# A change to a kernel

A Trainium2 kernel in raw Bass. Each change is traced through the code before it is run; then its result is given, and at the end why.

## The inputs

From the reference program:

~~~python
D_MODEL = 1024
BATCH = 1
SEQ = 512
DEPTH = 2
GRID_W = 64
N_MEM = 256
HEAD_DIM = 64
N_BRANCH = 4
BRANCH_WIDTH = D_MODEL // N_BRANCH
IN_WIDTH = 9 * BRANCH_WIDTH
RET_HEADS = BRANCH_WIDTH // HEAD_DIM
RET_CHUNK = 128
ROPE_THETA = 10000.0
POOL_WINDOWS = (2, 4, 8, 16)
POOL_GROUPS = len(POOL_WINDOWS)
POOL_GROUP_DIM = BRANCH_WIDTH // POOL_GROUPS
NA_HEADS = BRANCH_WIDTH // HEAD_DIM
NA_WIN_ROWS = 8
NA_WIN_COLS = 16
NA_QBLOCK_COLS = 16
NA_KBLOCK_COLS = 2 * NA_QBLOCK_COLS
MEM_HEADS = BRANCH_WIDTH // HEAD_DIM
FF_HIDDEN = -(-8 * D_MODEL // (3 * 256)) * 256
NEG_INF = -1e30
EPS = 1e-6
MEM_LEN = 256
NORM_EPS = 1e-6
BLOCK = 128
SWA_HEADS = 8
SWA_KV_HEADS = 2
SWA_WINDOW = 128
MLA_HEADS = 8
MLA_Q_RANK = 384
MLA_KV_RANK = 256
MLA_NOPE_DIM = 64
MLA_ROPE_DIM = 32
MLA_V_DIM = 64
A_Q = SWA_HEADS * HEAD_DIM
A_KV = SWA_KV_HEADS * HEAD_DIM
EVEN_IN = A_Q + 2 * A_KV + MLA_Q_RANK + MLA_KV_RANK + MLA_ROPE_DIM
DIL_HEADS = D_MODEL // HEAD_DIM
X_HEADS = 4
def setup_inputs(seed=0):
    out = dict(first_inputs(seed))
    for name, value in second_inputs(seed + 1).items():
        if name != "x":
            out[name + "_2"] = value
    return out
def setup_inputs(seed=0):
    import zlib
    import numpy as np
    out = dict(_drawn_inputs(seed))
    spreads = {}
    factors = {'norm_mem_g': 8.0,
     'ret_norm_g': 6.57,
     'pool_scale': 4.115,
     'na_q_norm_g': 8.0,
     'na_k_norm_g': 8.0,
     'na_rpb': 8.0,
     'mem_q_norm_g': 8.0,
     'mem_k_norm_g': 8.0,
     'norm_ffn_g': 2.91,
     'l0_mix_norm_2': 8.0,
     'l0_sinks_2': 64.0,
     'l0_q_norm_2': 8.0,
     'l0_kv_norm_2': 8.0,
     'l0_x_norm_2': 8.0,
     'l0_mem_norm_2': 8.0,
     'l0_ffn_norm_2': 8.0,
     'l1_mix_norm_2': 8.0,
     'l1_x_norm_2': 8.0,
     'l1_mem_norm_2': 8.0,
     'l1_ffn_norm_2': 25.116,
     'final_norm_2': 7.848}
    for name, (base, spread) in spreads.items():
        noise = np.random.default_rng([zlib.crc32(name.encode()), seed]).standard_normal(out[name].shape)
        drawn = base * np.exp(spread * noise) if base else spread * noise
        out[name] = __import__('jax').numpy.asarray(drawn.astype(out[name].dtype))
    for name, factor in factors.items():
        out[name] = (out[name] * factor).astype(out[name].dtype)
    return out
~~~

## The kernel

This version passes the check below. Parts that the changes do not touch are left out, as marked.

~~~python
from contextlib import ExitStack, contextmanager
import numpy as np
import concourse.bass as bass
from concourse import mybir
F32 = mybir.dt.float32
F32R = mybir.dt.float32r
I32 = mybir.dt.int32
ACT = mybir.ActivationFunctionType
ALU = mybir.AluOpType
AX_X = mybir.AxisListType.X
P = 128
D = 1024
S = 512
MEM = 256
HD = 64
KT = D // P
# ... lines 17 to 25 left out
DELTA = S + MAX_REACH
EPS = 1e-6
NEG = -1e30
THETA = 10000.0
RW, RA, RD = 4, 4, 2
# ... lines 31 to 33 left out
    at = 0
# ... lines 35 to 70 left out
    def take(self, name):
        i = self.n.get(name, 0)
        self.n[name] = i + 1
        return i
    def at(self, name, i):
        return i + 1 + CREDIT.get(name, 0) + self.loop.get(SAME.get(name, name), 0)
    def last(self, name):
        return self.at(name, self.n.get(name, 0) - 1)
# ... lines 79 to 102 left out
        self.ins, self.order = ins, order
    def then_inc(self, sem, by):
        self.ins.then_inc(sem, by)
        self.order.last, self.order.item = sem, None
        self.order.count(sem)
    def release(self, pa_done, i):
        self.ins.then_inc(pa_done[i % RA], 1)
        self.order.last, self.order.item = pa_done[i % RA], i
class InOrder:
    def __init__(self, eng, counts, nc):
        self.eng, self.counts, self.last, self.item = eng, counts, None, None
# ... lines 114 to 129 left out
    def tensor_tensor(self, *args):
        self.wait()
        return Signalled(self.vector.tensor_tensor(*args), self)
# ... lines 133 to 135 left out
    def scalar_tensor_tensor(self, *args):
        self.wait()
        return Signalled(self.vector.scalar_tensor_tensor(*args), self)
# ... lines 139 to 153 left out
class Phase:
    def __init__(self, kind, pairs, out, params=None, layer=0):
        self.kind, self.pairs, self.out, self.params, self.layer = kind, pairs, out, params or {}, layer
        self.blocks = ((0, 2), (1,), (3,)) if kind in ("dil", "mla") else ((0, 1), (2, 3))
        self.tiles = [(j, blocks) for blocks in self.blocks for j in range(2)]
    def rows(self, j):
# ... lines 160 to 164 left out
    def q_slot(self, p, j):
        if self.kind == "na":
            return 2 + p % 2
        return 2 * ((p + 1) % 2) + j if self.kind == "mla" else p % 2
    def k_slot(self, p, j):
        if self.kind == "mla":
            return 2 * ((p + 1) % 2) + j
        if self.kind == "na":
            return 2 + p % 2
        return p if self.kind == "mem" else p % 2
    def key_tiles(self, i):
        if self.kind in ("dil", "mla"):
# ... lines 177 to 180 left out
    def parts(self, blocks):
        at = 0
# ... lines 183 to 186 left out
    def width(self, blocks):
# ... lines 188 to 190 left out
    def values(self, vbuf, p, j, kt):
# ... lines 192 to 197 left out
        elif self.kind == "mem":
            a = 1024 + kt * 256 + p * P + HD * j
        else:
# ... lines 201 to 207 stand in the diff
CROSS_BESIDE = ([[("Cq", 2)], [("Cq", 3)]],
                [[("K", 1), ("Cq", 2)], [("V", 0), ("V", 1)], [("Cq", 3)], [("K", 2)], [("V", 2), ("V", 3)], [("K", 3)]])
def cross_steps(layer):
    units, beside = 2 * CROSS.pairs, CROSS_BESIDE[layer]
# ... lines 212 to 226 left out
def before_front(mem, na, l):
    turn = [(mem, 0, "Tr")] if l == 0 else []
    return [(mem, 0, "Cq"), (mem, 1, "Cq"), (na, 0, "Cq"), (mem, 0, "Nq"), (mem, 1, "Nq"),
            (mem, 0, "Km"), (mem, 0, "Vm"), *turn, (mem, 1, "Vm"), (mem, 0, "Nk"), (mem, 1, "Km")]
def front(mem, na):
# ... lines 232 to 241 stand in the diff
        [(RET, 1, "Tv"), (RET, 1, "Cp"), (RET, 2, "X"), (RET, 3, "D")],
    ]
    return one_run((mem, na), beside)
def second(swa, mla):
    beside = [
# ... lines 247 to 271 stand in the diff
            for what in "SN":
                for one in (s, s + 1):
                    yield (what, *tiles[one])
        for one in beside[s // 2]:
            yield ("piece", *one)
        for what, behind in (("T", 2), ("O", 4)):
# ... lines 278 to 283 stand in the diff
NA_FIRST = tuple(int(np.clip(c * QB - 8, 0, GRID_W - KB)) for c in range(GRID_W // QB))
NA_TILES = tuple((f // GC, f // GC + QB // GC) for f in NA_FIRST)
def by_column_group(ap):
    return ap.rearrange("p (r g c) -> p g r c", r=ROWS, c=GC)
def schedule(ph):
    n = len(ph.tiles)
    total = ph.pairs * n
    for s in range(0, total + 4, 2):
# ... lines 292 to 301 left out
        else:
            yield "piece", ph, (s - total) // 2, "Begin"
        for what, behind in (("T", 2), ("O", 4)):
# ... lines 305 to 310 stand in the diff
        def sb(name, shape, dt=F32):
            return ctx.enter_context(nc.sbuf_tensor(name, shape, dt))
        def sem(name):
            return ctx.enter_context(nc.semaphore(name))
        x = sb("x_res", [P, KT, S])
        h_hi, h_lo = sb("h_hi", [P, KT, S], F32R), sb("h_lo", [P, KT, S], F32R)
        with nc.sbuf_tensor("b_hi", [P, KT, S], F32R) as b_hi, nc.sbuf_tensor("b_lo", [P, KT, S], F32R) as b_lo:
# ... lines 318 to 320 left out
        w_hi, w_lo = sb("w_hi", [P, RW, 1024], F32R), sb("w_lo", [P, RW, 1024], F32R)
# ... lines 322 to 325 left out
        rx = sb("rx", [P, S])
        pair2 = sb("pair2", [P, 2, S])
        qs = sb("qs", [P, 2, S])
# ... lines 329 to 332 left out
        qbuf, kbuf = qk[:, 0:4], qk[:, 4:8]
        vbuf = sb("vbuf", [P, 2048])
        work = sb("work", [P, 8, S])
# ... lines 336 to 343 stand in the diff
        lg = sb("lg", [P, 5, 8])
        rm_cols = sb("rm_cols", [P, 2, MT])
# ... lines 346 to 349 left out
        band, band_keys, band_values = mrg[:, 5, 0:2 * P], mrg[:, 6], mrg[:, 7]
# ... lines 351 to 361 left out
        rooted_turns = sq
# ... lines 363 to 366 left out
        turned = work[:, 7]
# ... lines 368 to 378 left out
        pa = [ctx.enter_context(nc.psum_tensor(f"pa{i}", [P, S], F32)) for i in range(RA)]
        pd = [ctx.enter_context(nc.psum_tensor(f"pd{i}", [P, S], F32)) for i in range(RD)]
# ... lines 381 to 384 left out
        wsplit = sem("wsplit")
        cdone = sem("cdone")
        const_in, mats_in = sem("const_in"), sem("mats_in")
# ... lines 388 to 391 left out
        pa_full = sem("pa_full")
        pa_done = [sem(f"pa_done{b}") for b in range(RA)]
# ... lines 394 to 399 stand in the diff
        n_full = sem("n_full")
        pv_done = sem("pv_done")
# ... lines 402 to 414 left out
        ang_full, trig_full = sem("ang_full"), sem("trig_full")
# ... lines 416 to 424 left out
        ac, dc = sem("ac"), sem("dc")
# ... lines 426 to 430 left out
        def wait_read(eng, n, i):
            b, count = n.bank(i)
            eng.wait_ge(pa_done[b], count)
# ... lines 434 to 436 left out
        def _(sp):
            sp.dma_start(par[:], dram["par"]).then_inc(const_in, 16)
            def load(at, row):
                if at >= RR:
                    sp.wait_ge(wsplit, at - RR + 1)
                sp.dma_start(raw[:, at % RR], dram["w"][row]).then_inc(loaded[at % RR], 16)
            def load_halves(at, row, half):
                sp.wait_ge(wsplit, at - RR + 1)
                part = dram["w"][row:row + 2, :, 512 * half:512 * half + 512].rearrange("a p n -> p a n")
                sp.dma_start(raw[:, at % RR].rearrange("p (a n) -> p a n", a=2), part).then_inc(loaded[at % RR], 16)
# ... lines 447 to 451 left out
            def straight(first, last, ahead):
                if first % RR:
                    load(first, first + ahead)
                    first += 1
                if last % RR:
                    straight(first, last - 1, ahead)
                    return load(last - 1, last - 1 + ahead)
                with sp.Fori(first // RR, last // RR) as i:
                    for j in range(RR):
                        sp.wait_ge(wsplit, (i - 1) * RR + j + 1)
                        sp.dma_start(raw[:, j], dram["w"][bass.ds(i * RR + j + ahead, 1)].rearrange("a p n -> (a p) n"))\
                          .then_inc(loaded[j], 16)
            load(0, FRONT[0])
            for k in range(KT):
                if k == KT // 2:
# ... lines 467 to 473 stand in the diff
                begin = l * (LAYER - missing)
                for k, row in enumerate(FRONT):
                    if l or k >= RR:
                        load_any(begin + k, l * LAYER, row)
                    if l == 0 and k == RR:
                        sp.dma_start(rope[:, 0:2], dram["rope1"]).then_inc(rope_in, 16)
# ... lines 480 to 483 left out
            ahead = 2 * missing + 3
# ... lines 485 to 492 left out
        def _(pool):
            def split(i, j, first):
                pool.wait_ge(loaded[j % RR], (i * (RW // RR) + j // RR + 1) * 16)
                if not first:
                    pool.wait_ge(cdone, (i - 1) * RW + j + 1)
# ... lines 498 to 503 left out
                for at in range(0, 1024, 256):
                    part = slice(at, at + 256)
# ... lines 506 to 518 left out
        def _(pe):
# ... lines 520 to 529 left out
            def bank_a():
                i = n.take("pa_done")
                wait_read(pe, n, i - RA)
                return pa[i % RA]
            def bank_d():
                i = n.take("pd_done")
                pe.wait_ge(pd_done, n.free("pd_done", i, RD))
                return pd[i % RD]
# ... lines 538 to 558 left out
            def linear(bank, src=H, k_n=KT, k_0=0, width=S, slot=None, w_0=0, hold=None, waits=None):
                s = next_chunk() if slot is None else slot
                split, n.late_split = n.late_split, None
                inside, n.inside = n.inside, []
                starts = n.n["cdone"] == 1
                own = waits
                def waits(k):
                    if inside and k in ((3, 5) if k_n == KT else (1, 3)):
                        turn = inside.pop(0)
                        if turn:
                            turn()
                    if starts:
                        wait_first_chunk(k)
                    if split:
                        pe.wait_ge(split_full, split - (k_n - 1 - k))
                    elif own:
                        own(k)
                ins = products(bank[:, 0:width], [w_tile(s, w_0 + k) for k in range(k_n)],
                               [act_tile(src, k_0 + k) for k in range(k_n)], hold=hold, waits=waits)
                assert not inside
                if split and not starts:
                    n.sum_up()
                return ins
# ... lines 582 to 606 left out
            def row_tiles(at, k_n, first=False, last=False):
                bank, slot, k_0, w_0 = at
# ... lines 609 to 637 left out
            def stream_norm(final=False):
# ... lines 639 to 643 left out
                def sum_up():
# ... lines 645 to 647 left out
                    mm(bank[:, :], ones, pair2[:, last % 2], start=False, stop=True).then_inc(acc_used, 1)
                if final:
# ... lines 650 to 674 stand in the diff
                        pe.wait_ge(split_full, n.last("split_full"))
                    linear(bank, MN, width=MEM).then_inc(cdone, 1)
                elif what == "Vm":
                    values_of_memory(p, MN)
                elif what == "Tr":
# ... lines 680 to 686 stand in the diff
                    if ph.kind == "dil":
                        begin_tile(next_chunk(), KT - 1, 3 if p else KT - 1)
# ... lines 689 to 691 left out
                elif what in ("Cp", "Z"):
                    linear(bank_a()).then_inc(cdone, 1)
                elif what == "Cv":
                    linear(bank_a()).then_inc(cdone, 1)
# ... lines 696 to 698 left out
                elif what == "Kx":
                    bank = bank_a()
                    if p == 0:
                        pe.wait_ge(mem2_back, 32)
                    linear(bank, EARLY, width=MEM).then_inc(cdone, 1)
# ... lines 704 to 713 stand in the diff
                    k_n = 3 if what == "Q" else 2
                    bank = bank_a()
                    pe.wait_ge(latent_sq_full, 5 if what == "Q" else 2)
# ... lines 717 to 719 left out
                    ins.then_inc(pa_full, 1)
# ... lines 721 to 727 left out
                elif what == "U":
                    if p == 0:
                        pe.wait_ge(split_full, n.latents["NV"])
# ... lines 731 to 733 left out
                    for i in (2 * p, 2 * p + 1):
# ... lines 735 to 740 left out
                        if i < ST - 1:
                            n.take("pa_full")
                            ins.then_inc(pa_full, 1)
                        else:
                            ins.then_inc(cdone, 1)
                elif what == "A":
                    if p % 2 == 0:
                        n.half_slot = next_chunk()
                    if p == 0:
# ... lines 750 to 761 stand in the diff
                    if (ph.kind, p, what) in (("mem", 1, "Nk"), ("na", 0, "Nq")):
                        bank = bank_a()
# ... lines 764 to 766 left out
                elif what == "Tv":
                    wait_read(pe, n, n.vt_item)
                    for first, last in ((0, 4), (4, 7)) if ph.kind == "na" else ((0, 4),):
# ... lines 770 to 775 left out
                        ins.then_inc(pa_full, 1)
                elif what in ("Cg", "L"):
                    linear(bank_a()).then_inc(cdone, 1)
                elif what == "Cm":
# ... lines 780 to 790 stand in the diff
            def attend(ph):
                for what in ph.pieces():
                    piece(ph, 0, what)
                run(schedule(ph))
            def run(steps):
                base, asked, two = {}, [], []
                for what, ph, p, a in steps:
# ... lines 798 to 801 left out
                    parts = list(ph.parts(blocks))
                    if what == "S":
                        if a == 0:
                            if (ph.kind, p) in n.ready:
                                pe.wait_ge(qk_full, n.at("qk_full", n.ready.pop((ph.kind, p))))
# ... lines 807 to 813 left out
                        one = []
# ... lines 815 to 1040 left out
            def first_memory_root():
# ... lines 1042 to 1046 left out
                ins.then_inc(pa_full, 1)
            for k in range(KT):
                prepared()
            for l in range(2):
# ... lines 1051 to 1053 left out
                mem, na = Phase("mem", 2, 6), Phase("na", 2, 4)
                for k, one in enumerate(before_front(mem, na, l)):
                    if l == 0 and k == 2:
                        pe.wait_ge(mats_in, 16)
# ... lines 1058 to 1064 left out
                gates()
                residual((m_hi, m_lo), prepare=True, each=True)
# ... lines 1067 to 1076 stand in the diff
            piece(swa, 0, "Tv")
            run(second(swa, mla))
            def half_residual():
# ... lines 1080 to 1083 left out
                for c in range(4):
                    s = next_chunk() if c else None
                    for m in range(2):
                        ins = linear(bank_d(), B, 4, 4, slot=s, w_0=4 * m) if c else end_tile()
                        if m == 0:
                            n.take("pd_full")
                            ins.then_inc(pd_full, 1)
# ... lines 1091 to 1111 left out
        def _(act):
# ... lines 1113 to 1115 left out
            def chain(ins):
                ins.then_inc(ac, 1)
                act.wait_ge(ac, n.at("ac", n.take("ac")))
# ... lines 1119 to 1129 left out
            def take_a(out, fn=ACT.Copy, by_chunk=True, view=None, **kw):
                if by_chunk:
                    n.take("cdone")
                i = full_a(by_chunk)
                src = pa[i % RA][:, :] if view is None else view(pa[i % RA])
                f(out, src, fn, **kw).release(pa_done, i)
                return i
# ... lines 1137 to 1153 left out
            def exact_root(out, i, width=S, kept=mean, size=D):
# ... lines 1155 to 1159 left out
                f(out, out, ACT.Exp, scale=-0.5).then_inc(rs_full, 1)
            def root_and_square(r, r2, mean_square, scale, **kw):
# ... lines 1162 to 1164 left out
                return f(r2, r, ACT.Square, scale=1.0 if not kw else (0.5 * scale) ** 0.5).then_inc(rs_full, 1)
# ... lines 1166 to 1171 left out
            def prepare(m, name=None):
# ... lines 1173 to 1177 left out
                f(pair2[:, i % 2], x[:, m], ACT.Square).then_inc(sx_full, 1)
            def log_and_exp():
                nc.scalar.preload_act_table_set("natural_log_exp_and_others")
            def wait_late():
                act.wait_ge(late, n.at("late", n.take("late")))
# ... lines 1183 to 1196 stand in the diff
                    act.wait_ge(qk_full, n.at("qk_full", n.rooted[-3]))
                g = n.take("root")
# ... lines 1199 to 1201 left out
            def not_here():
                n.take("cdone")
                return n.take("pa_done")
            def values_of_memory(c, out, wide, which, first=0):
# ... lines 1206 to 1211 left out
                for k in range(MT):
                    at = first + wide * k + P * (c - 1)
                    ins = f(out[:, at:at + 2 * P], pa[i % RA][:, 2 * P * k:2 * P * k + 2 * P], ACT.Copy,
                            scale=rm_cols[:, which, k:k + 1])
# ... lines 1216 to 1233 stand in the diff
                    values_of_memory(p, vbuf, 2 * P, 0, first=1024)
                elif what == "Tr":
# ... lines 1236 to 1270 left out
                elif what == "Tv":
                    at = (p % 2) * 1024
                    take_a(vbuf[:, at:at + 512], by_chunk=False)
                    take_a(vbuf[:, at + 512:at + 896], by_chunk=False, view=lambda b: b[:, 0:384])
# ... lines 1275 to 1282 stand in the diff
                        load(kbuf[HD:96, k], kbuf[HD:96, 0], kr_full)
                elif what in ("Qs", "Vs"):
                    for k, m in enumerate(range(3) if what == "Qs" else range(3, 5)):
                        wait_read(act, n, n.latents[m])
# ... lines 1287 to 1292 left out
                elif what == "U":
                    if p:
                        n.take("cdone")
                    for i in (2 * p, 2 * p + 1):
                        at = vbuf[:, i * 512:i * 512 + 512]
                        k = full_a(i == ST - 1)
                        f(at, pa[k % RA][:, :], ACT.Copy).release(pa_done, k)
                elif what == "A":
# ... lines 1301 to 1311 stand in the diff
                    f(kbuf[0:HD, ph.k_slot(p, 0)], bank[0:HD, :], ACT.Copy).then_inc(kcopy, 1)
                    n.take("kcopy")
# ... lines 1314 to 1321 left out
            def run(steps):
                banks = 0
                for what, ph, p, a in steps:
                    tiles = len(ph.tiles)
                    if what == "piece":
                        if a == "Tv" and ph.kind == "dil" and p >= 2:
# ... lines 1328 to 1334 stand in the diff
                    if what == "S":
                        if (p, a) == (0, 0):
# ... lines 1337 to 1342 left out
                        for q, i, k0, kn, at in ph.parts(blocks):
                            c = 2 * (g % 4) + q
                            ins = f(pr[:, g % 5, at:at + kn * P], src[:, at:at + kn * P], ACT.Exp, bias=nm[:, c:c + 1],
                                    scale=1.0 if bare else -1.0, accum_out=ls[:, c:c + 1])
# ... lines 1347 to 1498 left out
            for l in range(2):
# ... lines 1500 to 1507 left out
                mem, na = Phase("mem", 2, 6), Phase("na", 2, 4)
# ... lines 1509 to 1529 left out
                def sines(number):
                    if number < 2:
# ... lines 1532 to 1537 stand in the diff
                            f(mem2_hl[0][:, k], mem2_raw[:, k], ACT.Copy, scale=col("b0_mem", k)).then_inc(mem2_hi, 1)
                        for at in (0, 1024):
# ... lines 1540 to 1545 left out
                ffn("b0_mix" if l == 1 else "a1_mix", sines if l == 1 else None)
            stream_norm()
# ... lines 1548 to 1557 stand in the diff
            piece(swa, 0, "Tv")
            run(second(swa, mla))
# ... lines 1560 to 1577 left out
            for k in range(KT):
                act.wait_ge(t_full, n.at("t_full", n.take("t_full")))
                act.dma_start(dram["out"][k], mrg[:, k]).then_inc(out_in, 16)
            act.wait_ge(out_in, 16 * KT)
        @block.vector
        def _(dve):
            n = Counts()
            v = InOrder(dve, n, nc)
            def chain(ins):
                ins.then_inc(dc, 1)
                dve.wait_ge(dc, n.at("dc", n.take("dc")))
            def full_d(by_chunk):
                i = n.take("pd_done")
                if by_chunk:
                    dve.wait_ge(cdone, n.last("cdone"))
                else:
                    dve.wait_ge(pd_full, n.at("pd_full", n.take("pd_full")))
                return i
# ... lines 1596 to 1657 left out
            def late_a(dst):
# ... lines 1659 to 1661 left out
                v.tensor_tensor(dst, pa[i % RA][:, :], rx[:, :], ALU.mult).then_inc(late, 1)
            def rooted(dst, grouped=False, scale=None):
# ... lines 1664 to 1670 left out
                if scale is None:
                    ins = v.tensor_tensor(dst, src, root, ALU.mult)
# ... lines 1673 to 1701 stand in the diff
                wait_root()
                chain(scaled(out, out, gain, pair2[:, g % 2, 0:width]))
                better_root(i, g, width)
                v.scalar_tensor_tensor(out, rope[:, 3, 0:width], 1.5, out, ALU.subtract, ALU.mult).then_inc(qk_full, 1)
# ... lines 1706 to 1708 left out
            def piece(ph, p, what):
                if what in ("Cq", "Ck"):
                    if ph.kind in ("na", "mem"):
# ... lines 1712 to 1719 stand in the diff
                    of_memory(kbuf[:, p, 0:MEM], rm_a)
                elif what in ("Vm", "Vx"):
# ... lines 1722 to 1738 left out
                elif what == "Cp":
                    for _ in range(2):
                        chain(next(n.pool))
                    rooted(flat(p, 0, S))
                    n.pool_item.append(n.n["pa_done"] - 1)
# ... lines 1744 to 1760 stand in the diff
                    wide = MEM if ph.kind == "mem" else S
                    head_normed(kbuf[:, ph.k_slot(p, 0), 0:wide], ph.params["k"], wide)
# ... lines 1763 to 1767 left out
                    of_memory(early_keys[:, p], rm_early)
                elif what == "L":
# ... lines 1770 to 1778 stand in the diff
                    note_a()
                elif what in ("NQ", "NV"):
                    if what == "NV" or p == 0:
                        wait_root()
                    if what == "NQ":
                        tiles, r, up, out = range(p, min(p + 1, 3)), latent_root[0], 4, (h_lo, h_hi)
                        before = n.latent
                    else:
                        tiles, r, up, out = range(3, 5), latent_root[1], 3, (b_lo, b_hi)
                        before = None
                    for k in tiles:
                        gain = col("b0_qn", k) if k < 3 else col("b0_kvn", k - 3)
                        one = k + up, to_t(lambda o: scaled(o, crope[:, k], gain, r)), out
# ... lines 1792 to 1802 left out
                elif what == "A":
# ... lines 1804 to 1809 left out
                    v.tensor_tensor(x[:, p], x[:, p], pa[i % RA][:, :], ALU.add).release(pa_done, i)
                elif what == "Cg":
# ... lines 1812 to 1819 stand in the diff
                    piece(ph, 0, what)
                run(schedule(ph))
            def run(steps):
                gs = {}
                for what, ph, p, a in steps:
# ... lines 1825 to 1852 left out
                    elif what == "N":
# ... lines 1854 to 1861 left out
                        for q, i, k0, kn, at in ph.parts(blocks):
                            c, part = cols.start + q, pr[:, g % 5, at:at + kn * P]
# ... lines 1864 to 2150 left out
            for l in range(2):
# ... lines 2152 to 2157 left out
                mem = Phase("mem", 2, 6, {"q": sgain[:, 2 * l + 1:2 * l + 2], "k": col(f"a{l}_mk")})
                na = Phase("na", 2, 4, {"q": sgain[:, 2 * l:2 * l + 1], "k": col(f"a{l}_nak")}, l)
# ... lines 2160 to 2173 left out
                if l == 0:
                    ffn("a1_mix")
# ... lines 2176 to 2191 stand in the diff
            piece(swa, 0, "Tv")
            dve.wait_ge(aux_in[7], 16)
# ... lines 2194 to 2226 left out
    out, at = [], 0
# ... lines 2228 to 2295 left out
        for name, key in (("mix", "norm_mix_g"), ("mem", "norm_mem_g"), ("ffn", "norm_ffn_g"), ("ret", "ret_norm_g"),
                          ("pool", "pool_scale")):
            put(f"a{l}_{name}", a[key][l])
        for name, key in (("naq", "na_q_norm_g"), ("nak", "na_k_norm_g"), ("mq", "mem_q_norm_g"),
                          ("mk", "mem_k_norm_g")):
            put(f"a{l}_{name}", np.concatenate([a[key][l]] * 2))
        for name, key in (("decf", "ret_decay_fwd"), ("decb", "ret_decay_bwd")):
            c = COLS[f"a{l}_{name}"]
            par[:, c:c + 4] = a[key][l][None]
        for name, key in (("mix", "mix_norm"), ("x", "x_norm"), ("mem", "mem_norm"), ("ffn", "ffn_norm")):
# ... lines 2306 to 2321 left out
    dil = np.where(count > 0, np.log(np.maximum(count, 1)), NEG)
# ... lines 2323 to 2328 left out
    mats = np.zeros((P, 5, P), np.float32)
# ... lines 2330 to 2337 left out
    rope = np.stack([np.cos(ang), np.sin(ang) * np.where(r % HD < 32, -1, 1)[:, None]], axis=1).astype(np.float32)
# ... lines 2339 to 2362 left out
    tabs, delta, mats, rope1, cnt = _tables()
# ... lines 2364 to 2373 left out
    dram = {k: nc.dram_tensor(f"in_{k}", v.shape, mybir.dt.from_np(v.dtype), kind="ExternalInput").ap()
            for k, v in arrays.items()}
# ... lines 2376 to 2380 left out
~~~

## The check

Each version is built for the chip and then run in the instruction-level simulator with its race detector on. The run must end, and the outputs must be finite and agree with the reference within bounds. A version can fail by a data race, a semaphore race, a deadlock, NaN or inf, wrong values, a read of memory that it has not written, or a refusal by the build. The simulator fills memory that was never written with NaN and refuses most reads of bytes that still belong to an earlier tile. The race detector takes semaphore waits and drains, with what follows from them, as order. Queue order serves between TensorE's matmuls and transposes, except in the row-tile case below; on another engine it does not order a compute instruction's write after an earlier compute instruction's read, whatever the distance. It also counts as data races, when nothing orders them, two engines on one PSUM bank and 32-partition quadrant, reads included; two matmuls from different row tiles of one tiling mode into one bank and quadrant; and two Pool instructions in which different Q7 cores both read or both write the same 16 partitions, the cores being counted from each operand's start partition. A wait on an engine's compute instruction covers its earlier compute instructions. Most reads of SBUF or PSUM bytes last written under another tensor's name are refused, padding included.

## Change 1, to the kernel above

~~~diff
--- before.py
+++ after.py
@@ -201,7 +201,7 @@
             a = kt * 512 + p * P + HD * j
         return vbuf[:, a:a + HD]
     def pieces(self):
-        return {"dil": ("Cq", "Rq", "Ck", "Rk", "Cv", "Tv")}[self.kind]
+        return {"dil": ("Cq", "Wq", "Rq", "Ck", "Wk", "Rk", "Cv", "Tv")}[self.kind]
 RET, LAT = Phase("ret", 2, 0), Phase("latents", 1, 0)
 CROSS = Phase("cross", 4, 4)
 CROSS_FIRST = ([("Cq", 0), ("Cq", 1)], [("Cq", 0), ("Cq", 1), ("K", 0)])
@@ -232,10 +232,10 @@
     beside = [
         [(mem, 0, "Dl"), (mem, 1, "Nk"), (na, 0, "Nq"), (na, 0, "Ck"), (na, 0, "Cv"), (na, 0, "Nk")],
         [(na, 0, "Tv"), (na, 1, "Cq"), (RET, 0, "G"), (na, 1, "Ck"), (na, 1, "Nq"), (RET, 0, "D")],
-        [(RET, 0, "Cq"), (RET, 0, "Rq"), (RET, 0, "Ck"), (na, 1, "Nk")],
-        [(RET, 0, "Rk"), (RET, 0, "Cg"), (RET, 0, "X"), (RET, 1, "D")],
-        [(RET, 1, "X"), (RET, 1, "Cq"), (RET, 1, "Rq"), (RET, 1, "Ck")],
-        [(RET, 1, "Rk"), (na, 1, "Cv")],
+        [(RET, 0, "Cq"), (RET, 0, "Wq"), (RET, 0, "Rq"), (RET, 0, "Ck"), (na, 1, "Nk")],
+        [(RET, 0, "Wk"), (RET, 0, "Rk"), (RET, 0, "Cg"), (RET, 0, "X"), (RET, 1, "D")],
+        [(RET, 1, "X"), (RET, 1, "Cq"), (RET, 1, "Wq"), (RET, 1, "Rq"), (RET, 1, "Ck")],
+        [(RET, 1, "Wk"), (RET, 1, "Rk"), (na, 1, "Cv")],
         [(na, 1, "Tv"), (RET, 1, "Cg")],
         [(RET, 0, "Cv"), (RET, 0, "Cp")],
         [(RET, 0, "Tv"), (RET, 1, "Cv"), (RET, 2, "D")],
@@ -247,25 +247,28 @@
         [(LAT, 4, "L"), (swa, 1, "Cq")],
         [(swa, 1, "Rq"), (LAT, 0, "L"), (LAT, 0, "Vs"), (LAT, 1, "L"), (LAT, 0, "V")],
         [(LAT, 0, "NV"), (LAT, 2, "L"), (swa, 2, "Cq")],
-        [(swa, 2, "Rq"), (swa, 3, "Cq"), (LAT, 0, "Qs"), (LAT, 0, "Kr"), (LAT, 0, "Q"), (CROSS, 0, "Md")],
+        [(swa, 2, "Rq"), (swa, 3, "Cq"), (LAT, 0, "Qs"), (swa, 3, "Wq"), (LAT, 0, "Kr"), (LAT, 0, "Q"),
+         (CROSS, 0, "Md")],
         [(LAT, 0, "NQ"), (swa, 3, "Rq"), (LAT, 0, "U"), (LAT, 1, "NQ"), (LAT, 1, "U")],
-        [(CROSS, 0, "Kx"), (CROSS, 0, "Tr"), (LAT, 0, "Rr"), (CROSS, 1, "Kx"), (LAT, 2, "NQ"), (LAT, 3, "NQ")],
+        [(CROSS, 0, "Kx"), (CROSS, 0, "Tr"), (CROSS, 1, "Kx"), (LAT, 2, "NQ"), (LAT, 3, "NQ")],
         [(CROSS, 0, "Vx"), (CROSS, 1, "Vx"), (LAT, 0, "Rc"), (mla, 0, "Cm")],
-        [(mla, 0, "Rq"), (mla, 0, "Rq2"), (CROSS, 2, "Kx"), (mla, 1, "Cm")],
-        [(mla, 1, "Rq"), (mla, 1, "Rq2"), (CROSS, 2, "Vx")],
+        [(CROSS, 2, "Kx"), (mla, 1, "Cm")],
+        [(CROSS, 2, "Vx")],
         [(CROSS, 3, "Vx")],
         [(mla, 2, "Cm")],
         [(LAT, 0, "A"), (LAT, 1, "A")],
-        [(mla, 2, "Rq"), (mla, 2, "Rq2"), (LAT, 2, "A")],
+        [(LAT, 2, "A")],
         [(LAT, 3, "A"), (mla, 3, "Cm")],
-        [(mla, 3, "Rq"), (mla, 3, "Rq2"), (LAT, 4, "A"), (LAT, 5, "A")],
+        [(LAT, 4, "A"), (LAT, 5, "A")],
         [(LAT, 6, "A")],
         [(LAT, 7, "A")],
         [(CROSS, 3, "Kx"), (CROSS, 0, "Mk")],
         [], [], [(mla, 0, "Begin")], [(mla, 1, "Begin")],
     ]
-    return one_run((swa, mla), beside)
-def one_run(phases, beside):
+    after = {0: [(swa, 1, "Wq")], 2: [(swa, 2, "Wq"), (LAT, 1, "Ws")], 5: [(mla, 2, "Ws")], 6: [(mla, 1, "Ws")],
+             9: [(mla, 0, "Ws")], 12: [(mla, 1, "Ws")]}
+    return one_run((swa, mla), beside, after)
+def one_run(phases, beside, after=None):
     tiles = [(ph, p, a) for ph in phases for p in range(ph.pairs) for a in range(len(ph.tiles))]
     for s in range(0, len(tiles) + 4, 2):
         if s < len(tiles):
@@ -278,6 +281,8 @@
             for one in (s - behind, s - behind + 1):
                 if 0 <= one < len(tiles):
                     yield (what, *tiles[one])
+        for one in (after or {}).get(s // 2, ()):
+            yield ("piece", *one)
 BESIDE_RET = ([("Z", 0), ("X", 3)], [("P", 3)], [("Z", 1), ("P", 2)], [("P", 3)], [("Z", 2), ("P", 2)],
               [("Es", 0), ("P", 2)], [("Z", 3)], [("P", 9)], [("E", 0)])
 GC = 8
@@ -305,6 +310,8 @@
             for one in (s - behind, s - behind + 1):
                 if 0 <= one < total:
                     yield (what, ph, *divmod(one, n))
+        if s < total and p + 1 < ph.pairs and a < 4:
+            yield "piece", ph, p + 1, ("Wq", "Wk")[a // 2]
 def build(nc, dram):
     ctx = ExitStack()
     with ctx:
@@ -336,8 +343,8 @@
         sm, pr, pt, sg = work[:, 0:4], work[:, 0:5], work[:, 5:7], work[:, 4:8]
         tabs = sb("tabs", [P, S])
         rope = sb("rope", [P, 4, S])
-        mats = sb("mats", [P, 5, P])
-        ident, blockones, ones, swap64, swap96 = (mats[:, k] for k in range(5))
+        mats = sb("mats", [P, 3, P])
+        ident, blockones, ones = (mats[:, k] for k in range(3))
         par = sb("par", [P, NCOL])
         epst = sb("epst", [P, 2])
         nm, ls, rl, es = (sb(n, [P, 8]) for n in ("nm", "ls", "rl", "es"))
@@ -394,6 +401,9 @@
         pd_full, pd_done = sem("pd_full"), sem("pd_done")
         sq_full, sq_used = sem("sq_full"), sem("sq_used")
         qk_full = sem("qk_full")
+        straight_full = sem("straight_full")
+        columns_full = sem("swapped_columns")
+        latent_q = sem("latent_q")
         kcopy = sem("kcopy")
         m_full = sem("m_full")
         e_full = sem("e_full")
@@ -467,7 +477,7 @@
                     load(1, FRONT[1])
                 sp.dma_start(x[:, k], dram["x"][:, k]).then_inc(x_in[k], 16)
             sp.dma_start(mraw, dram["mem"]).then_inc(aux_in[6], 16)
-            sp.dma_start(mats[:], dram["mats"]).then_inc(mats_in, 16)
+            sp.dma_start(mats[:], dram["mats"][:, 0:3]).then_inc(mats_in, 16)
             n_front = len(FRONT)
             missing = 24 + 5 * KT - n_front
             for l in range(2):
@@ -650,25 +660,11 @@
                     sum_up()
                 else:
                     n.late_split, n.sum_up = split, sum_up
-            def rot(mat):
-                i = n.take("roped") % 2
-                bank = bank_d()
-                wait_read(pe, n, n.qs_item[i])
-                n.take("pd_full")
-                mm(bank[:, :], mat, qs[:, i], start=True, stop=True).then_inc(pd_full, 1)
-                return n.take("qk_full")
-            n.qs_item = [0, 0]
-            n.qs_n = 0
             n.ready = {}
             n.latents = {}
-            def note_qs():
-                n.qs_item[n.qs_n % 2] = n.n["pa_done"] - 1
-                n.qs_n += 1
             def piece(ph, p, what):
                 if what in ("Cq", "Ck"):
                     linear(bank_a()).then_inc(cdone, 1)
-                    if ph.kind not in ("na", "mem"):
-                        note_qs()
                 elif what == "Km":
                     bank = bank_a()
                     if p == 0:
@@ -680,7 +676,7 @@
                     if ph.kind == "mem":
                         pe.wait_ge(rm_full, 1)
                     turn_root(rm_a if ph.kind == "mem" else rm_early)
-                elif what in ("D", "X", "Dl", "G"):
+                elif what in ("D", "X", "Dl", "G", "Wq", "Wk", "Ws"):
                     pass
                 elif what == "Begin":
                     pe.wait_ge(*n.po_release[0])
@@ -704,10 +700,9 @@
                 elif what == "Vx":
                     values_of_memory(p, EARLY)
                 elif what == "Kr":
+                    pe.wait_ge(columns_full, 1)
                     linear(bank_a()).then_inc(cdone, 1)
-                    note_qs()
-                elif what == "Rr":
-                    n.inside.append(lambda: rot(swap96))
+                    n.take("qk_full")
                 elif what in ("Qs", "Vs"):
                     pass
                 elif what in ("Q", "V"):
@@ -750,12 +745,8 @@
                         pe.wait_ge(*n.banded)
                     ins = linear(bank_a(), B, 4, 0, slot=n.half_slot, w_0=4 * (p % 2))
                     ins.then_inc(*((cdone, 1) if p % 2 else (half_full, 1)))
-                elif what in ("Rq", "Rk", "Rq2"):
-                    def turn_here():
-                        n.ready[ph.kind, p] = rot(swap96 if ph.kind == "mla" else swap64)
-                    if ph.kind == "ret":
-                        n.inside.append(None)
-                    n.inside.append(turn_here)
+                elif what in ("Rq", "Rk"):
+                    n.ready[ph.kind, p] = n.take("qk_full")
                 elif what in ("Nq", "Nk"):
                     n.ready[ph.kind, p] = n.take("qk_full")
                     wide = MEM if (ph.kind, what) == ("mem", "Nk") else S
@@ -780,11 +771,10 @@
                     s = next_chunk()
                     if p == 0:
                         pe.wait_ge(split_full, n.latents["NQ"])
+                    pe.wait_ge(columns_full, p + 2)
                     for j in range(2):
-                        ins = linear(bank_a(), H, 3, 4, slot=s, w_0=3 * j)
-                        note_qs()
-                        n.take("pa_full")
-                        ins.then_inc(pa_full, 1)
+                        linear(bank_a(), H, 3, 4, slot=s, w_0=3 * j).then_inc(latent_q, 1)
+                        n.ready[ph.kind, p] = n.take("qk_full")
                     linear(bank_a(), B, 2, 6, slot=s, w_0=6).then_inc(cdone, 1)
                     n.take("kcopy")
                     n.take("kcopy")
@@ -1067,10 +1057,10 @@
                 ffn(memory2_next=l == 1)
             stream_norm()
             linear(bank_a()).then_inc(cdone, 1)
-            note_qs()
+            n.take("qk_full")
             swa, mla = Phase("swa", 4, 0), Phase("mla", 4, 4)
-            n.inside += [None, lambda: rot(swap64)]
             piece(swa, 0, "Cq")
+            piece(swa, 0, "Wq")
             piece(swa, 0, "Rq")
             piece(swa, 0, "Cv")
             piece(LAT, 3, "L")
@@ -1183,14 +1173,29 @@
             def finish_a(buf, fn):
                 wait_late()
                 f(buf, buf, fn).release(pa_done, n.take("pa_done"))
-            n.in_qs = []
             n.latents = {}
             n.rooted = []
-            def to_qs(scale=1.0, by_chunk=True):
-                n.in_qs.append(n.take("qk_full"))
-                if len(n.in_qs) > 2:
-                    act.wait_ge(qk_full, n.at("qk_full", n.in_qs[-3]))
-                return take_a(qs[:, (len(n.in_qs) - 1) % 2], by_chunk=by_chunk, scale=scale)
+            n.to_swap, n.swapped, n.columns = [], [], []
+            def swap_later(scale=1.0):
+                n.to_swap.append((not_here(), scale))
+            def swap_halves():
+                i, scale = n.to_swap.pop(0)
+                k = n.take("swaps")
+                act.wait_ge(straight_full, n.at("straight_full", k))
+                if k >= 2:
+                    act.wait_ge(qk_full, n.at("qk_full", n.swapped[k - 2]))
+                for at in range(0, P, 32):
+                    ins = f(qs[at:at + 32, k % 2], pa[i % RA][at ^ 32:(at ^ 32) + 32, :], ACT.Copy, scale=scale)
+                ins.release(pa_done, i)
+            def swap_columns(ahead, tiles):
+                c = n.n["cdone"] + ahead
+                n.columns.append(c)
+                act.wait_ge(wsplit, n.at("wsplit", c))
+                for w in (w_hi, w_lo):
+                    part = w[:, c % RW].rearrange("p (k n) -> p k n", n=P)[:, 0:tiles]
+                    for to, at in ((96, 80), (112, 64)):
+                        ins = f(part[:, :, to:to + 16], part[:, :, at:at + 16].bitcast(F32), ACT.Copy)
+                ins.then_inc(columns_full, 1)
             def head_root(user, width=S):
                 n.rooted.append(user)
                 if len(n.rooted) > 2 and n.rooted[-3] is not None:
@@ -1216,18 +1221,18 @@
                 ins.release(pa_done, i)
             def piece(ph, p, what):
                 if what in ("Cq", "Ck"):
-                    scale = {"dil": 0.125, "swa": 0.125}.get(ph.kind, 1.0) if what == "Cq" else 1.0
                     if (ph.kind, p, what) == ("na", 0, "Cq"):
-                        n.take("qk_full")
                         n.unsquared = not_here()
                     elif ph.kind in ("na", "mem"):
-                        n.take("qk_full")
                         wait_read(act, n, not_here())
                         square(qbuf[:, ph.q_slot(p, 0)] if what == "Cq" else kbuf[:, ph.k_slot(p, 0)])
                     else:
-                        to_qs(scale)
+                        swap_later(0.125 if what == "Cq" and ph.kind in ("dil", "swa") else 1.0)
+                elif what in ("Wq", "Wk"):
+                    swap_halves()
+                elif what == "Ws":
+                    swap_columns(p, 6 if ph.kind == "mla" else KT)
                 elif what == "Km":
-                    n.take("qk_full")
                     wait_read(act, n, not_here())
                     square(kbuf[:, p, 0:MEM], MEM)
                 elif what == "Vm":
@@ -1275,8 +1280,9 @@
                 elif what == "L":
                     n.latents[p] = not_here()
                 elif what == "Kr":
-                    to_qs()
-                    n.latents["key"] = n.in_qs[-1]
+                    assert n.columns.pop(0) == n.n["cdone"]
+                    not_here()
+                    n.latents["key"] = n.take("turned")
                 elif what == "Rc":
                     act.wait_ge(qk_full, n.at("qk_full", n.latents["key"]))
                     for k in range(1, 4):
@@ -1301,11 +1307,13 @@
                     n.take("pa_done")
                     if p % 2:
                         n.take("cdone")
-                elif what in ("Rq", "Rk", "Rq2", "Rr"):
-                    n.take("turned")
+                elif what in ("Rq", "Rk"):
+                    n.swapped.append(n.take("turned"))
                 elif what == "Cm":
+                    assert n.columns.pop(0) == n.n["cdone"]
                     for j in range(2):
-                        to_qs(96.0 ** -0.5, by_chunk=False)
+                        n.take("pa_done")
+                        n.take("turned")
                     n.take("cdone")
                     i = full_a(True)
                     bank = pa[i % RA]
@@ -1328,7 +1336,6 @@
                             act.wait_ge(pv_done, n.at("pv_done", n.first_pv + tiles * (p - 1) - 1))
                         if a == "Cm" and p >= 2:
                             act.wait_ge(m_full, n.at("m_full", n.first_m + tiles * (p - 1) - 1))
-                        banks += a in ("Rq", "Rk", "Rq2", "Rr")
                         piece(ph, p, a)
                         continue
                     j, blocks = ph.tiles[a]
@@ -1532,6 +1539,8 @@
                         for k in (2 * number, 2 * number + 1):
                             act.wait_ge(ang_full, k + 1)
                             f(rope[:, k], mrg[:, k], ACT.Sin).then_inc(trig_full, 1)
+                        if number == 1:
+                            f(rope[96:P, 3], rope[HD:96, 3], ACT.Copy).then_inc(trig_full, 1)
                     if number == 1:
                         act.wait_ge(aux_in[6], 16 * n.n["mem_in"])
                         for k in range(KT):
@@ -1548,10 +1557,12 @@
             act.wait_ge(mem2_kept, 32)
             load(band, dram["tabs"][:, 1024:1280], aux_in[7])
             load(tabs[:], dram["tabs"][:, 512:1024], aux_in[5])
-            to_qs()
-            n.take("turned")
+            swap_later()
+            swap_halves()
+            n.swapped.append(n.take("turned"))
             swa, mla = Phase("swa", 4, 0), Phase("mla", 4, 4)
             piece(swa, 0, "Cq")
+            piece(swa, 0, "Wq")
             piece(swa, 0, "Rq")
             piece(swa, 0, "Cv")
             piece(LAT, 3, "L")
@@ -1673,29 +1684,35 @@
                 else:
                     ins = v.scalar_tensor_tensor(dst, src, scale, root, ALU.mult, ALU.mult)
                 ins.release(pa_done, i)
-            def roped(out, rows, tables, width=S, with_root=True, parts=pair2, turns=rope):
+            def straight(scale=1.0, parts=pair2, turns=rope):
+                n.take("cdone")
+                dve.wait_ge(cdone, n.last("cdone"))
+                i = n.take("pa_done")
+                n.to_turn.append(i)
+                v.scalar_tensor_tensor(parts[:, 0], pa[i % RA][:, :], scale, turns[:, 0], ALU.mult, ALU.mult)\
+                    .then_inc(straight_full, 1)
+            def roped(out, with_root=True, parts=pair2, turns=rope):
                 n.take("qk_full")
                 q = n.take("roped") % 2
-                wait_read(dve, n, n.qs_item[q])
-                v.tensor_tensor(parts[:, 0], qs[:, q], turns[:, tables], ALU.mult).then_inc(dc, 1)
-                c = n.at("dc", n.take("dc"))
-                i = full_d(False)
-                v.tensor_tensor(parts[:, 1], pd[i % RD][:, :], turns[:, tables + 1], ALU.mult).then_inc(pd_done, 1)
-                dve.wait_ge(dc, c)
-                dve.wait_ge(pd_done, n.at("pd_done", i))
+                wait_read(dve, n, n.to_turn.pop(0))
+                chain(v.tensor_tensor(parts[:, 1], qs[:, q], turns[:, 1], ALU.mult))
                 if not with_root:
-                    return v.tensor_tensor(out, parts[rows, 0], parts[rows, 1], ALU.add)
-                chain(v.tensor_tensor(parts[rows, 0], parts[rows, 0], parts[rows, 1], ALU.add))
-                return v.tensor_tensor(out, parts[rows, 0], rx[rows, :], ALU.mult)
-            n.qs_item = [0, 0]
-            n.qs_n = 0
+                    return v.tensor_tensor(out, parts[:, 0], parts[:, 1], ALU.add)
+                chain(v.tensor_tensor(parts[:, 0], parts[:, 0], parts[:, 1], ALU.add))
+                return v.tensor_tensor(out, parts[:, 0], rx[:, :], ALU.mult)
+            def roped_columns(out, rows, scale=1.0):
+                n.take("qk_full")
+                i = n.take("pa_done")
+                last = slice(HD, 96)
+                chain(v.scalar_tensor_tensor(out[rows], pa[i % RA][rows, :], scale, rope[rows, 2], ALU.mult, ALU.mult))
+                v.scalar_tensor_tensor(pair2[last, 1], pa[i % RA][96:P, :], scale, rope[96:P, 3], ALU.mult, ALU.mult)\
+                    .release(pa_done, i)
+                return v.tensor_tensor(out[last], out[last], pair2[last, 1], ALU.add)
+            n.to_turn = []
             n.latent = None
-            def note_a(k=1, is_qs=False):
+            def note_a(k=1):
                 for _ in range(k):
                     n.take("pa_done")
-                if is_qs:
-                    n.qs_item[n.qs_n % 2] = n.n["pa_done"] - 1
-                    n.qs_n += 1
             def head_normed(out, gain, width=S):
                 n.take("qk_full")
                 g, i = n.take("root"), n.take("pa_done")
@@ -1712,8 +1729,10 @@
                         rooted(qbuf[:, ph.q_slot(p, 0)] if what == "Cq" else kbuf[:, ph.k_slot(p, 0)],
                                ph.kind == "na")
                     else:
-                        n.take("cdone")
-                        note_a(1, True)
+                        straight(0.125 if what == "Cq" and ph.kind in ("dil", "swa") else 1.0,
+                                 t if ph.kind == "ret" else pair2, rooted_turns if ph.kind == "swa" else rope)
+                elif what in ("Wq", "Wk", "Ws"):
+                    pass
                 elif what == "Cv":
                     rooted(turned, ph.kind == "na")
                 elif what == "Km":
@@ -1744,17 +1763,11 @@
                 elif what == "Tv":
                     note_a(2 if ph.kind == "na" else 1)
                 elif what == "Rq":
-                    if ph.kind == "mla":
-                        roped(qbuf[0:96, ph.q_slot(p, 0)], slice(0, 96), 2, with_root=False).then_inc(qk_full, 1)
-                    else:
-                        roped(qbuf[:, ph.q_slot(p, 0)], slice(0, P), 0, with_root=ph.kind == "ret",
-                              parts=t if ph.kind == "ret" else pair2,
-                              turns=rooted_turns if ph.kind == "swa" else rope).then_inc(qk_full, 1)
-                elif what == "Rq2":
-                    roped(qbuf[0:96, ph.q_slot(p, 1)], slice(0, 96), 2, with_root=False).then_inc(qk_full, 1)
+                    roped(qbuf[:, ph.q_slot(p, 0)], ph.kind == "ret", t if ph.kind == "ret" else pair2,
+                          rooted_turns if ph.kind == "swa" else rope).then_inc(qk_full, 1)
                 elif what == "Rk":
-                    roped(kbuf[:, ph.k_slot(p, 0)], slice(0, P), 0, with_root=ph.kind != "dil",
-                          parts=t if ph.kind == "ret" else pair2).then_inc(qk_full, 1)
+                    roped(kbuf[:, ph.k_slot(p, 0)], ph.kind == "ret", t if ph.kind == "ret" else pair2)\
+                        .then_inc(qk_full, 1)
                 elif what == "Nq":
                     head_normed(qbuf[:, ph.q_slot(p, 0)], ph.params["q"])
                 elif what == "Nk":
@@ -1770,9 +1783,10 @@
                     rooted(crope[:, p])
                 elif what == "Kr":
                     n.take("cdone")
-                    note_a(1, True)
-                elif what == "Rr":
-                    roped(kbuf[HD:96, 0], slice(HD, 96), 2).then_inc(qk_full, 1)
+                    dve.wait_ge(cdone, n.last("cdone"))
+                    rows = slice(HD, 96)
+                    chain(roped_columns(kbuf[:, 0], rows))
+                    v.tensor_tensor(kbuf[rows, 0], kbuf[rows, 0], rx[rows, :], ALU.mult).then_inc(qk_full, 1)
                 elif what in ("Qs", "Vs"):
                     pass
                 elif what in ("Q", "V"):
@@ -1812,8 +1826,9 @@
                     rooted(silu[:, p])
                 elif what == "Cm":
                     n.take("cdone")
-                    note_a(1, True)
-                    note_a(1, True)
+                    for j in range(2):
+                        dve.wait_ge(latent_q, 2 * p + j + 1)
+                        roped_columns(qbuf[:, ph.q_slot(p, j)], slice(0, 96), 96.0 ** -0.5).then_inc(qk_full, 1)
                     note_a()
             def attend(ph):
                 for what in ph.pieces():
@@ -2176,16 +2191,15 @@
                 else:
                     ffn("b0_mix", memory2_root, beside=lambda number: angles(number) if number < 2 else memory2_sum())
             stream_norm()
-            dve.wait_ge(trig_full, 4)
+            dve.wait_ge(trig_full, 5)
             dve.wait_ge(mem2_kept, 32)
             chain(v.tensor_scalar(nsink[:, :], par[:, COLS["b0_sink"]:COLS["b0_sink"] + 8], -1.0, None, ALU.mult))
-            n.take("cdone")
-            note_a(1, True)
             swa, mla = Phase("swa", 4, 0), Phase("mla", 4, 4)
-            piece(swa, 0, "Cq")
             for k in range(2):
                 chain(v.tensor_tensor(rooted_turns[:, k], rope[:, k], rx[:, :], ALU.mult))
-            roped(band_keys, slice(0, P), 0, with_root=False, turns=rooted_turns).then_inc(qk_full, 1)
+            straight(turns=rooted_turns)
+            roped(band_keys, False, turns=rooted_turns).then_inc(qk_full, 1)
+            piece(swa, 0, "Cq")
             piece(swa, 0, "Rq")
             piece(swa, 0, "Cv")
             piece(LAT, 3, "L")
~~~

### Trace

1. Hunks in order.
 - `pieces`, `front`, `second`, `one_run` and `schedule` gain Wq/Wk/Ws, and Rq2 and Rr go.
 - `mats` shrinks from 5 to 3 matrices, in SBUF and in the DMA.
 - Three semaphores are new: `straight_full`, `swapped_columns` (`columns_full`), `latent_q`.
 - PE loses `rot` with its pd bank. Kr and Cm wait `columns_full`, and Cm signals `latent_q` instead of `pa_full`.
 - ACT loses `to_qs` and gains `swap_halves` (pa to `qs`) and `swap_columns` (inside `w_hi`, `w_lo`). The `banks` correction goes, and one copy into `rope[96:P, 3]` is added.
 - DVE gets `straight`, a new `roped`, and `roped_columns`. It now waits `trig_full` 5.

2. Is the swap arithmetic right? `swap_halves` writes `qs[at:at+32]` from bank rows `at ^ 32`: 0 from 32, 32 from 0, 64 from 96, 96 from 64. That is the half swap of a 64-wide head, and starts are at quadrants. The scale is 0.125 for Cq of dil and swa both in `straight` and in `swap_later`. Roots: ret keeps `rx`, swa uses `rooted_turns`, and Kr multiplies by `rx` at its end. Same product as before.

3. The columns: 96..111 copy 80..95, and 112..127 copy 64..79. So bank rows 96..127 are the swapped rope part of rows 64..95. They are multiplied by `rope[96:P, 3]`, which ACT copies from rows 64..95 of the sines. DVE waits five increments: two tables per `sines(number)`, two calls, plus this one. The copy follows the sine signalled on `trig_full` through the ordered wrapper `f`. Nope rows 0..63 lose only the sine term, which `swap96` left at 0 there. The values agree if the tables keep that layout; those lines are left out.

4. Operands of `roped_columns`: PSUM `pa[...][96:P]` with SBUF `rope[96:P, 3]`, output `pair2[64:96, 1]`. There is one PSUM input, as the Trainium skill's PSUM page asks. The final add takes two SBUF inputs both starting at 64, hence one quadrant. The output add reads `pair2` after the wrapper's wait on the release, and `out` after `chain`. In ACT the F32R destination is written from a bitcast F32 source. Reads and writes of the two copies (80..95 to 96..111, 64..79 to 112..127) are disjoint.

5. Do the asserts on `n.columns` hold? Steps are numbered by the list in `second`, with n the cdone count.
 - After step 2, `(LAT, 1, "Ws")` records n+1. Step 3 takes swa 3 Cq (n), then Kr at n+1. Equal.
 - After step 5, ahead 2: step 6 takes Vx, Vx, then Cm 0 at n+2.
 - After step 6, ahead 1: Kx 2, then Cm 1.
 - After step 9, ahead 0: Cm 2 is first in step 10.
 - After step 12, ahead 1: A2 has taken none, A3 takes n, Cm 3 is n+1.
 All five match. PE waits 1 at Kr and p+2 = 2, 3, 4, 5 at Cm, the order in which ACT increments.

6. Is the weight slot safe? ACT waits `wsplit` for chunk c before writing slot c % 4. Pool refills that slot only after cdone of c, which PE signals after waiting `columns_full`. Transitive. Can ACT's wait stall all? For c = n+2, Pool needs cdone of chunk n-2, which is Kx 0 of step 5. PE meets that before anything depends on this ACT wait. Whether `at("wsplit", c)` carries the loop offset lies in left-out `SAME` lines.

7. Straight and swap handshake. DVE reads bank i, signals `straight_full` k+1, then ACT reads the same bank and releases it, so no two engines read the bank together. DVE then waits that release before reading `qs`. For k ≥ 2 ACT waits the `qk_full` of swap k-2. In front: swaps are RET0 q, k, RET1 q, k; at k=2 `n.swapped` already has RET0's two entries. In second: band is followed by swa 0..3, each W after the previous R but one at least. At step 3, swa 2 Rq precedes swa 3 Wq. The index exists every time.

8. Numbering of `qk_full`. DVE now raises it in the order swa 2 Rq, Kr, swa 3 Rq, then two per Cm. PE takes one at Kr, one at Rq, and two in Cm, keeping the last in `n.ready`. ACT takes `turned` at the same places, and `latents["key"]` is Kr's. The old Cq-time `qk_full` takes on ACT are gone together. The counts line up.

9. Intermediates live longer now: `straight` writes `parts[:, 0]` at Cq, and `roped` reads it at Rq. Who overwrites it?
 - Step 3: swa 3 Cq writes `pair2[:, 0]`, then Kr writes `pair2[64:96, 1]` only. Slot 0 survives until step 4's Rq.
 - swa 1 and 2 cross one step boundary each, with Rq first in the next.
 - Front: RET uses `t`. Ck of step 2 is followed by `(na, 1, "Nk")`, whose printed part uses `pair2` and `rope[:, 3]`, then Wk, Rk at step 3. Step 5 likewise.
 The S, N, T and O bodies of DVE are left out, so their use of `t` and `pair2` is not visible.

10. Does the earlier `qbuf` write race with scores? Cm 1 now writes slots 0, 1 at step 7 while swa 3 read slot 1 in steps 6 and 7. Cm 2 writes 2, 3 at step 10, where pair 0's last tiles read them. DVE waits `latent_q` 2p+j+1, raised by PE matmuls issued after those scores. A wait on an engine's compute instruction covers its earlier compute instructions. Cm 3 at step 13 is the same against pair 1. For Kr, `kbuf[64:96, 0]` is not a swa operand, as those keys sit in `band_keys`.

11. Could PSUM banks deadlock? Cq's bank i stays held until Wq. In step 3 the items held are swa 3's and then Kr's, against four pa banks, and the old pd bank for `rot` is gone on PE and DVE, with ACT's `banks` correction. In step 2 of front, Ck and Nk take two. Cm takes three, two released by DVE and one by ACT, with no mutual wait. Which banks T uses is left out.

12. The start of second: DVE builds `rooted_turns`, needing `rx`, so PE's read of `pair2` for the sum is complete before `straight` writes `pair2[:, 0]`. The same-engine overwrite of `parts[:, 0]` after `roped`'s read is ordered by the wrapper's wait on `qk_full`.

13. `schedule`: dil has n = 6, with a = 0, 2, 4, so Wq follows a = 0 and Wk a = 2. That fits Cq at 0 and Rq, Ck at 2 if the left-out lines say so. `mats[:, 0:3]` keeps ident, blockones and ones in order.

14. Weighing: no printed line yields a fault. The riskiest new access is the early DVE write of `qbuf` in Cm, closed by `dve.wait_ge(latent_q, 2 * p + j + 1)`. Next is the in-place column copy, closed by `pe.wait_ge(columns_full, p + 2)`. The leftover doubt is an unseen overwrite of `t` or `pair2`, which would show as a race or wrong values. The forecast is a pass.

Verdict before the run: it passes the check (chance of passing: 77 in 100).

### Result

The version passed the check. It also gave the right result on a Trainium2 chip.

## Why change 1 passed

A near version failed with a data race:

~~~text
PsumBankConflict: PSUM bank conflict (core 0): DVE READ(pa0) and the earlier Activation READ(pa0) both use PSUM bank 0, partitions 0-31, and nothing orders them: the earlier instruction is Activation instruction #93 and engine DVE is only synchronized with Activation instructions through #91.
Prior Instruction I-14536 : ACT Activation wait:S[e_full]>=6 out=[dt.float32@qs_set+32768:[[1024, 32], [1, 512]]] in=[dt.float32@pa0_set:[[512, 32], [1, 512]], 0, 1, 0] func=ActivationFunctionType.Copy 
[cut]
~~~

From that version to this one:

~~~diff
--- before.py
+++ after.py
@@ -1178,15 +1178,12 @@
             n.to_swap, n.swapped, n.columns = [], [], []
             def swap_later(scale=1.0):
-                i = not_here()
-                n.to_swap.append((i, n.last("cdone"), scale))
+                n.to_swap.append((not_here(), scale))
             def swap_halves():
-                i, chunk, scale = n.to_swap.pop(0)
+                i, scale = n.to_swap.pop(0)
                 k = n.take("swaps")
-                act.wait_ge(cdone, chunk)
+                act.wait_ge(straight_full, n.at("straight_full", k))
                 if k >= 2:
                     act.wait_ge(qk_full, n.at("qk_full", n.swapped[k - 2]))
                 for at in range(0, P, 32):
-                    if at == 96:
-                        act.wait_ge(straight_full, n.at("straight_full", k))
                     ins = f(qs[at:at + 32, k % 2], pa[i % RA][at ^ 32:(at ^ 32) + 32, :], ACT.Copy, scale=scale)
                 ins.release(pa_done, i)
@@ -1789,6 +1786,6 @@
                     dve.wait_ge(cdone, n.last("cdone"))
                     rows = slice(HD, 96)
-                    chain(roped_columns(pair2[:, 0], rows))
-                    v.tensor_tensor(kbuf[rows, 0], pair2[rows, 0], rx[rows, :], ALU.mult).then_inc(qk_full, 1)
+                    chain(roped_columns(kbuf[:, 0], rows))
+                    v.tensor_tensor(kbuf[rows, 0], kbuf[rows, 0], rx[rows, :], ALU.mult).then_inc(qk_full, 1)
                 elif what in ("Qs", "Vs"):
                     pass
~~~

The risky spot is the PSUM bank that one rotation product now shares. DVE's `straight` reads `pa[i % RA]` for the cosine term, and ACT's `swap_halves` reads the same bank for the swapped copies into `qs`. The check counts two engines on one bank and 32-partition quadrant as a race, reads included. `act.wait_ge(straight_full, n.at("straight_full", k))`, placed before the loop, keeps them apart: DVE's read has finished before ACT's first copy starts, and the bank is released only by the last copy.

The near version began with `act.wait_ge(cdone, chunk)`, which orders ACT only after the PE's matmul, and waited on `straight_full` only at `at == 96`. Its copies at 0, 32 and 64 could therefore run beside DVE's read. The message names ACT reading `pa0` from partition 0 on 32 partitions. Since the source is `at ^ 32`, this is the `at == 32` copy. Opposite it is "DVE READ(pa0)", partitions 0-31, likely the one in `straight`, since the DVE instruction is not named. The second hunk moves the intermediate of `Kr` from `pair2[:, 0]`, where `straight` keeps the cosine term of swa 3, into `kbuf`; it changes no order between PSUM reads, so it is not what removes the reported conflict.

The rule is in the check's text and in the message. The Trainium skill's PSUM page also reports ScalarE-read with VectorE-read on one bank and quadrant as a hardware error on trn2. The near version on a chip: not run.

The trace in hindsight. The forecast was right. Step 7 decided it: `straight_full` is raised by DVE's read, and ACT reads the bank only after it, "so no two engines read the bank together". The recounts hold: five `swap_columns` calls, `columns_full` waits of 1 and then 2 to 5, `trig_full` 4 + 1 = 5, and Cm 1, 2 and 3 at steps 7, 10 and 13. Steps 4 and 12 rest on the left-out wrapper lines, and steps 3, 6, 9, 11 and 13 each say that something is unseen. The pass settles those doubts for this build: no overwrite of `t` or `pair2`, no bank deadlock and no wrong table layout showed. The chip result separately supports the values.

To carry over. When a change makes a second engine read a PSUM bank that another engine also reads, check that semaphore waits or drains, with what follows from them (here a wait on a semaphore raised by the first reader), order the first read before the second reader's first access to any shared quadrant; waiting for the producing matmul alone does not separate two readers of its output.
